# A change to a kernel

A Trainium2 kernel in raw Bass. Each change is traced through the code before it is run; then its result is given, and at the end why.

## The inputs

From the reference program:

~~~python
D_MODEL = 1024
BATCH = 1
SEQ = 128
DEPTH = 2
DEC_BATCH = 1
DEC_SEQ = 512
PAST_LEN = 128
GRID_W = 64
HEAD_DIM = 64
H_A = 6
NA_ROWS = 8
NA_COLS = 16
NA_QCOLS = 16
NA_KCOLS = 32
H_B = 4
DQK_B = 32
DV_B = 64
H_C = 6
KV_C = 2
MIX_WIDTH = H_A * HEAD_DIM + H_B * DV_B + H_C * HEAD_DIM
IN_SIZES = (H_A * HEAD_DIM, H_A * HEAD_DIM, H_A * HEAD_DIM,
            H_B * 2 * DQK_B, H_B * 2 * DQK_B, H_B * DV_B,
            H_C * HEAD_DIM, KV_C * HEAD_DIM, KV_C * HEAD_DIM)
IN_WIDTH = sum(IN_SIZES)
N_KEYS = 128
N_EXPERTS = N_KEYS * N_KEYS
PEER_HEADS = 8
PEER_TOPK = 16
PEER_DQ = 256
PEER_TOK_BLOCK = 128
Q_BLOCK = 128
ROPE_THETA = 10000.0
EPS = 1e-6
kernel_name = "hybrid_dit_prefix_natten_diff_gqa_peer"
_drawn_inputs = setup_inputs
def setup_inputs(seed: int = 0) -> dict:
    key = jax.random.key(seed)
    ks = jax.random.split(key, 24)
    f32 = jnp.float32
    def nrm(k, shape, s=1.0):
        return jax.random.normal(k, shape, f32) * s
    return {
        "x_prompt": nrm(ks[0], (BATCH, SEQ, D_MODEL)),
        "x_sample": nrm(ks[1], (DEC_BATCH, DEC_SEQ, D_MODEL)),
        "cache_a_k": nrm(ks[2], (DEC_BATCH, DEPTH, PAST_LEN, H_A, HEAD_DIM)),
        "cache_a_v": nrm(ks[3], (DEC_BATCH, DEPTH, PAST_LEN, H_A, HEAD_DIM)),
        "cache_b_k": nrm(ks[4], (DEC_BATCH, DEPTH, PAST_LEN, H_B, 2, DQK_B)),
        "cache_b_v": nrm(ks[5], (DEC_BATCH, DEPTH, PAST_LEN, H_B, DV_B)),
        "cache_c_k": nrm(ks[6], (DEC_BATCH, DEPTH, PAST_LEN, KV_C, HEAD_DIM)),
        "cache_c_v": nrm(ks[7], (DEC_BATCH, DEPTH, PAST_LEN, KV_C, HEAD_DIM)),
        "c": nrm(ks[8], (DEC_BATCH, D_MODEL)),
        "c_ctx": nrm(ks[9], (D_MODEL,)),
        "w_mod": nrm(ks[10], (DEPTH, D_MODEL, 6 * D_MODEL), 0.5 * D_MODEL ** -0.5),
        "b_mod": nrm(ks[11], (DEPTH, 6 * D_MODEL), 0.02),
        "norm_g": 1.0 + nrm(ks[12], (DEPTH, 2, D_MODEL), 0.1),
        "w_in": nrm(ks[13], (DEPTH, D_MODEL, IN_WIDTH), D_MODEL ** -0.5),
        "w_out": nrm(ks[14], (DEPTH, MIX_WIDTH, D_MODEL), MIX_WIDTH ** -0.5),
        "na_rpb": nrm(ks[15], (DEPTH, H_A, 2 * NA_ROWS - 1, 2 * NA_COLS - 1), 0.1),
        "diff_lambda": nrm(ks[16], (DEPTH, 4, DQK_B), 0.1),
        "diff_subln": 1.0 + nrm(ks[17], (DEPTH, DV_B), 0.1),
        "gqa_qk_norm": 1.0 + nrm(ks[18], (DEPTH, 2, HEAD_DIM), 0.1),
        "peer_wq": nrm(ks[19], (DEPTH, D_MODEL, PEER_HEADS * PEER_DQ), D_MODEL ** -0.5),
        "peer_keys": nrm(ks[20], (DEPTH, PEER_HEADS, 2, N_KEYS, PEER_DQ // 2), (PEER_DQ // 2) ** -0.5),
        "peer_u": nrm(ks[21], (DEPTH, N_EXPERTS, D_MODEL), D_MODEL ** -0.5),
        "peer_v": nrm(ks[22], (DEPTH, N_EXPERTS, D_MODEL), PEER_HEADS ** -0.5),
        "final_g": 1.0 + nrm(ks[23], (D_MODEL,), 0.1),
    }
def setup_inputs(seed=0):
    import zlib
    import numpy as np
    out = dict(_drawn_inputs(seed))
    spreads = {}
    factors = {'cache_a_k': 3.011,
     'cache_c_k': 6.179,
     'cache_c_v': 5.4,
     'na_rpb': 8.0,
     'diff_lambda': 6.379,
     'diff_subln': 2.975}
    for name, (base, spread) in spreads.items():
        noise = np.random.default_rng([zlib.crc32(name.encode()), seed]).standard_normal(out[name].shape)
        drawn = base * np.exp(spread * noise) if base else spread * noise
        out[name] = jnp.asarray(drawn.astype(out[name].dtype))
    for name, factor in factors.items():
        out[name] = (out[name] * factor).astype(out[name].dtype)
    return out
~~~

## The kernel

This version passes the check below. Parts that the changes do not touch are left out, as marked.

~~~python
import math
from contextlib import ExitStack
import numpy as np
import concourse.bass as bass
from concourse import mybir
F32 = mybir.dt.float32
U32 = mybir.dt.uint32
ALU = mybir.AluOpType
ACT = mybir.ActivationFunctionType
AX_X = mybir.AxisListType.X
P = 128
D = 1024
HP = P // 2
KC = D // P
L = 2
# ... lines 16 to 24 left out
NQK = 14
VW = 768
NV = VW // P
NWIN = NQK + NV
# ... lines 29 to 39 left out
NMOD = 48
MQ = 4
MW = KC * P // MQ
NCHUNK = NMOD // 8
# ... lines 44 to 52 left out
COLS = [("bmod", L * NMOD), ("gain", L * 2 * KC), ("fgain", KC), ("qkgain", L * 2), ("subln", L)]
def offsets(parts):
    out, at = {}, 0
    for name, n in parts:
# ... lines 57 to 62 left out
def attention_plan():
    maps, items, units = [], [], []
    for kind, chunks in (("A", 3), ("B", 2), ("C", 3)):
        for ch in range(chunks):
            for t in range(LT):
                for hh in range(2):
                    per = 2 if kind == "B" else 1
                    for c in range(per):
# ... lines 71 to 75 left out
                        else:
                            q, k, kp, kn, cc = CQ + ch, CK, 64 * hh, 64, 0
                        maps.append(dict(kind=kind, q=q, k=k, kp=kp, kn=kn, cc=cc, t=t, c=c,
                                         head=2 * ch + hh, item=len(items)))
                    vcol = {"A": 64 * (2 * ch + hh), "B": 384 + 64 * (2 * ch + hh), "C": 640 + 64 * hh}[kind]
                    items.append(dict(kind=kind, t=t, hh=hh, vcol=vcol, last=len(maps) - 1,
                                      first=len(maps) - per, unit=len(units)))
                units.append(dict(t=t, chunk={"A": 0, "B": 3, "C": 5}[kind] + ch, last=len(items) - 1))
    return maps, items, units
def span(m):
    return COL_SPAN[m["t"]][0:2] if m["kind"] == "A" else (0, NLAT)
def width(m):
    return span(m)[1] + NCTX
MAPS, ITEMS, UNITS = attention_plan()
NMAP, NITEM, NUNIT = len(MAPS), len(ITEMS), len(UNITS)
# ... lines 91 to 98 stand in the diff
ROOT_AT = BSUM_AT + 3
O_AT = 5 * 512 + 192
BY_LAST = {it["last"]: i for i, it in enumerate(ITEMS)}
UNIT_BY_LAST = {ITEMS[u["last"]]["last"]: i for i, u in enumerate(UNITS)}
def pair_items(k):
    return [BY_LAST[n] for n in (2 * k, 2 * k + 1) if n in BY_LAST] if 0 <= k < NPAIR else []
def turn_wide(i):
    return width(ITEMS[i]) == TOK
def turn_at(i):
    return 4 * 512 if ITEMS[i]["hh"] == 0 else 5 * 512 + 384 if turn_wide(i) else 6 * 512
def turn_place(i, b):
    return (b + 1) % NB if ITEMS[i]["hh"] and turn_wide(i) else b
def turn_order(items):
    inner = [(i, b) for i in items for b in range(min(width(ITEMS[i]) // P, NB - 1))]
    return inner, [(i, NB - 1) for i in items if turn_wide(i)]
def narrow(k):
    return width(MAPS[2 * k]) <= 512
def score_home(k, x):
    return 2 * x + (k % 2 if narrow(k) else 0)
def score_free(k):
    if k == 0 or (k == 1 and narrow(0) and narrow(1)):
        return None
    return k - 2 if narrow(k) and narrow(k - 1) else k - 1
def pair_unit(k):
    return UNIT_BY_LAST.get(2 * k + 1) if 0 <= k < NPAIR else None
def shares(n, places):
    return [(i + 1) * n // places - i * n // places for i in range(places)]
FRONT_BLOCKS = ([0] * 3 + [2] * 10 + [0] * 13 + [2] * 4 + [0] * 3 + [2] * 8 + [0])
FRONT = len(FRONT_BLOCKS)
PICKS = (24, 39)
# ... lines 129 to 147 stand in the diff
    at = {}
    if l + 1 < L:
        spots = [FRONT_FIRST + FRONT_GAP * n for n in range(FRONT)]
        spots += [SLOTS * (LT - 1) + PICK_FIRST + int(PICK_GAP * n) for n in range(PICKS[l + 1])]
    else:
        spots = [FRONT_FIRST + FRONT_GAP * n for n in range(3)]
    for g in spots:
        place = divmod(g + later, SLOTS)
        at[place] = at.get(place, 0) + 1
    return at
ROW_CALLS = [dict(P=[0] + [0] * 13 + [2] * 4 + [3] * 3, A=shares(68, NPAIR), O=[3, 2, 2, 2, 2, 2, 2, 3] + [2],
                  Q=shares(24, HC)),
             dict(P=[0] + shares(28, NWIN), A=shares(60, NPAIR), O=shares(12, KC) + [0], Q=shares(29, HC))]
assert all(sum(map(sum, x.values())) == SLOTS + 1 for x in ROW_CALLS)
def norm_calls(ni):
    l, half = divmod(ni, 2)
# ... lines 164 to 167 left out
def ctx_buffers(l):
    phase = [("A" if k < A_PAIRS else "B") if p == "A" else p for p in "PAOQ"
             for k, n in enumerate(ROW_CALLS[l][p]) for _ in range(n)]
    sets = {"P": (0, 1, 2, 7, 8), "A": (0, 1, 2, 3, 8), "B": (0, 1, 2, 3, 4, 5), "O": (0, 1, 2, 3, 4, 5),
            "Q": (0, 1, 2, 6, 7, 8)}
    buf, before, enters, last = [], [], [], {}
    for s in range(SLOTS):
        now = set.intersection(*(set(sets[phase[min(max(s + x, 0), SLOTS - 1)]]) for x in range(-6, CTX_LAG + 2)))
        b = min(sorted(now), key=lambda x: last.get(x, -1))
        buf.append(b)
        before.append(last.get(b))
        enters.append(phase[s] == "Q" and b > 5 and (b not in last or phase[last[b]] != "Q"))
        last[b] = s
    return buf, before, enters, phase
CTX_BUF = [ctx_buffers(l) for l in range(L)]
# ... lines 183 to 211 stand in the diff
            for step in front_blocks(l + 1):
                plan += step
    return {key: n for n, key in enumerate(plan)}
BLOCK = block_plan()
ORDER = list(BLOCK)
def ctx_uses():
    uses = []
    for l in range(L + 1):
        if l:
            uses += [("sum", l, h) for h in range(2)]
        uses.append(("sq", l, 0))
        if l == L:
            break
        uses += [("proj", l, 0), ("proj", l, 1), ("cn", l, 0)] + [("proj", l, g) for g in (2, 3, 4)]
        for kind, n in (("A", 2), ("B", 4), ("C", 2)):
# ... lines 227 to 231 left out
        uses += [("q", l, 0), ("q", l, 1), ("ks", l, 0), ("q", l, 2), ("ks", l, 1), ("q", l, 3), ("ks", l, 2),
                 ("ks", l, 3)]
# ... lines 234 to 241 left out
def build(nc, a):
    with ExitStack() as ctx:
        def sb(name, shape, dt=F32):
            return ctx.enter_context(nc.sbuf_tensor(name, shape, dt))
        def sem(name):
            return ctx.enter_context(nc.semaphore(name))
# ... lines 248 to 251 left out
        modT = sb("modT", [P, L, NMOD, 2])
# ... lines 253 to 262 left out
        def at(off, *shape):
            n = int(np.prod(shape))
            assert off + n <= WORK
# ... lines 266 to 298 left out
        assert KEYS + HC * P <= H_AT
# ... lines 300 to 308 left out
        assert o + 1920 + 2 * HEADS <= act_at
# ... lines 310 to 317 left out
        assert X_AT + 2 * D + 7 * P <= TAIL
        def front_space(h_, qk_, v_, prob_, probT_, o_, keys_, scores_):
            return dict(h=at(h_, KC, P), qk=at(qk_, NQK, P), v=at(v_, VW), prob=at(prob_, KC, P),
                        probT=at(probT_, 6, P), sd=at(probT_, 4 * P), o=at(o_, KC, P), keys=at(keys_, HC, P),
                        scores=at(scores_, HC, P), qT=at(prob_, 2, 4, P), cvar=at(prob_ + 4 * P, 4 * P),
                        bvar=at(h_, 3, 2 * P))
        spaces = [front_space(R_AT, R_AT + 1024, R_AT + 2816, R_AT + 3584, R_AT + 4608, O_AT_ + 3 * D, O_AT_,
                              O_AT_ + 2 * D)]
        spaces += [front_space(0, 8192, KEYS, 1024, KEYS + 768, TAIL, 2048, 4096) for _ in range(L)]
        picks = [pick_space(R_AT + 1024, R_AT + 5120, TAIL + 512)] + [lat_pick] * L
        KEYS_BEFORE = [None] + [LT * l - (l - 1) - 3 for l in range(1, L)]
        psum = ctx.enter_context(nc.psum_tensor("psum", [P, 8, 512], F32))
        flat = psum[:].rearrange("p b n -> p (b n)")
        pair = [psum[:, 2 * i:2 * i + 2, :].rearrange("p b n -> p (b n)") for i in range(3)]
        def mod_home(l, c):
# ... lines 333 to 339 stand in the diff
            return psum[:, 3 + p % 2, :]
        def con(name, p=P):
            return const[0:p, CO[name]:CO[name] + dict(CONSTS)[name]]
        iota4 = con("iota16").unsqueeze(1).unsqueeze(1).to_broadcast([P, 2, TOPK, TOPK])
        def tab(name):
            return table[:, TO[name]:TO[name] + 512]
        def col(name, i):
            return cols[:, FO[name] + i:FO[name] + i + 1]
        inputs_in = sem("inputs_in")
        residual_in = sem("residual_in")
        silu_exp = sem("silu_exp")
        c_ready = sem("c_ready")
        lam_sum = sem("lam_sum")
        lam_exp = sem("lam_exp")
        lam_ready = sem("lam_ready")
        mod_row = sem("mod_row")
        mod_turned = sem("mod_turned")
        mod_read = sem("mod_read")
# ... lines 358 to 433 left out
        def rd(*key):
            return ctx_read[USE[key] % 2], USE[key] // 2 + 1
        def cbank(*key):
            return psum[:, 6 + USE[key] % 2, :]
# ... lines 438 to 443 left out
        PROJ = NWIN + HC
# ... lines 445 to 447 left out
        def row_count(l, m):
            before = l * sum(x % NBUF == m % NBUF for x in range(SLOTS * LT))
# ... lines 450 to 452 left out
        def go(front, n):
            for _ in range(n):
                next(front)
        block = ctx.enter_context(nc.Block())
        @block.sync
        def _(sp):
# ... lines 459 to 462 left out
            def keys_and_values(l):
                C = spaces[l]
                sp.wait_ge(*rd("proj", l, 4))
# ... lines 466 to 473 left out
            weights = {"mod": a["w_mod"], "win": a["w_in"], "wout": a["w_out"], "wq": a["w_query"],
# ... lines 475 to 484 left out
            sp.dma_start(a["out_yT"][:, :, 0:NLAT], h).then_inc(y_stored, 16)
            sp.wait_ge(y_stored, 16 * 2)
            sp.wait_ge(kv_stored, 16 * 4 * L)
        @block.tensor
        def _(pe):
            def take(*key):
                n = BLOCK[key]
                pe.wait_ge(landed[n % RING], 16 * (n // RING + 1))
                return ring[:, n % RING]
            def release(last, *key):
                last.then_inc(freed[BLOCK[key] % RING], 1)
            def mod_tile(l, j):
                c, k = j // KC, j % KC
                w = take("mod", l, j).rearrange("p c m -> p (c m)")
# ... lines 499 to 505 stand in the diff
                release(last, "mod", l, j)
            def mod_turn(l, c):
                pe.wait_ge(mod_row, NCHUNK * l + c + 1)
                if NCHUNK * l + c:
                    pe.wait_ge(mod_read, NCHUNK * l + c)
                out = mod_home(l, c)[1]
                for i in range(KC):
                    last = pe.transpose(out[:, 2 * i:2 * i + 2], mrow[0:2, i * P:(i + 1) * P],
                                        const[0:2, CO["ident"]:CO["ident"] + 2])
                last.then_inc(mod_turned, 1)
            def square_sum(ni, c):
                pe.wait_ge(sq_ready, KC * ni + c + 1)
                pe.matmul(psum[:, 2, :], con("ones"), sq[:, c % 2, :], start=(c == 0),
                          stop=(c == KC - 1)).then_inc(sum_step, 1)
# ... lines 520 to 522 left out
            def opening():
                for c in range(KC):
                    square_sum(0, c)
                    for j in (2 * c, 2 * c + 1):
                        mod_tile(0, j)
                    if c == 5:
                        mod_turn(0, 0)
                mod_turn(0, 1)
            def post(l, p):
                what, ch = POST[p]
                if p >= 2:
                    pe.wait_ge(post_fin, POSTS * l + p - 1)
                if l == 0 and p == 1:
                    pe.wait_ge(mod_read, 4)
                if what == "norm":
                    pe.wait_ge(c_sq, 4 * l + ch + 1)
                    pe.matmul(psum[:, 2, :], con("pairsum"), sq[:, ch % 2, :], start=True,
                              stop=True).then_inc(post_mm, 1)
                else:
                    pe.wait_ge(proj_evac, PROJ * l + ch + 1)
# ... lines 543 to 549 stand in the diff
                    w = take("win", l, i)
                    out = psum[:, i % 2, :]
                    for k in range(KC):
                        if i == 0:
                            pe.wait_ge(h_done, KC * 2 * l + k + 1)
                        if i < NQK:
                            last = pe.matmul(out, w[:, k, :], h[:, k, :], start=(k == 0), stop=(k == KC - 1))
                        elif k % 2:
                            t = k // 2
                            for x in range(KC):
                                last = pe.matmul(out[:, t * P:(t + 1) * P], h[:, x, t * P:(t + 1) * P], w[:, x, :],
                                                 start=(x == 0), stop=(x == KC - 1))
                        if k == KC - 1:
                            release(last, "win", l, i)
# ... lines 564 to 577 stand in the diff
                for k in range(NPAIR + 2):
                    n = 2 * k
                    if k < NPAIR:
                        if score_free(k) is not None:
                            pe.wait_ge(exp_done, NMAP * l + 2 * score_free(k) + 2)
                        two = [(MAPS[n + x], score(k, x)) for x in range(2)]
                        last = [None, None]
                        for lat in range(2):
                            for x, (m, ps) in enumerate(two):
                                kp, kn, t = m["kp"], m["kn"], m["t"]
                                q = qk[kp:kp + kn, m["q"], t * P:(t + 1) * P]
                                at_, nk = span(m)
                                if lat == 0:
                                    pe.matmul(ps[:, 0:nk], q, qk[kp:kp + kn, m["k"], at_:at_ + nk], start=True, stop=True)
                                else:
# ... lines 593 to 597 left out
                    if u is not None:
# ... lines 599 to 610 left out
                                                 start=(b == 0), stop=(b == nb - 1))
                        last.then_inc(pv_done, 1)
                    turned = pair_items(k - 1)
                    if turned:
                        pe.wait_ge(share_set, NMAP * l + ITEMS[turned[-1]]["last"] + 1)
                    if turned and turned[0] > 0:
                        pe.wait_ge(pt_done, NITEM * l + turned[0])
                    inner, outer = turn_order(turned)
                    for i, b in inner + outer:
                        if (i, b) in outer[:1] and u is not None:
                            pe.wait_ge(o_evac, NUNIT * l + u + 1)
                        at_ = turn_at(i) + turn_place(i, b) * P
                        first, end = ITEMS[i]["first"], ITEMS[i]["last"]
                        for n in range(first, end + 1):
                            last = pe.matmul(flat[:, at_:at_ + P], prob[:, n % NPROB, b * P:(b + 1) * P],
# ... lines 626 to 635 stand in the diff
                        if b:
                            pe.wait_ge(bn_var, 2 * l + b)
                        pe.matmul(psum[:, 7, :], con("pairsum"), bsq[:, b, :], start=True, stop=True).then_inc(bn_mm, 1)
            def out_projection(l):
                pe.wait_ge(o_evac, NUNIT * (l + 1))
                pe.wait_ge(bn_fin, 2 * (l + 1))
                for c in range(KC):
                    if c >= 2:
                        pe.wait_ge(wout_added, KC * l + c - 1)
                    w = take("wout", l, c)
                    for k in range(KC):
                        last = pe.matmul(psum[:, c % 2, :], w[:, k, :], oT[:, k, :], start=(k == 0), stop=(k == KC - 1))
                    release(last, "wout", l, c)
                    if c >= 1:
                        square_sum(2 * l + 1, c - 1)
            def queries(l):
                for s in range(HC + 1):
                    if s < HC:
                        if s >= 2:
                            pe.wait_ge(proj_evac, PROJ * l + NWIN + s - 1)
                        w = take("wq", l, s)
                        for k in range(KC):
                            if s == 0:
                                pe.wait_ge(h_done, KC * (2 * l + 1) + k + 1)
                            last = pe.matmul(psum[:, s % 2, :], w[:, k, :], h[:, k, :], start=(k == 0), stop=(k == KC - 1))
                        release(last, "wq", l, s)
                    if s >= 1:
# ... lines 663 to 665 left out
                        pe.wait_ge(proj_evac, PROJ * l + NWIN + r + 1)
                        if r >= 2:
                            pe.wait_ge(scores_in, HC * l + r - 1)
                        for t in range(LT):
                            last = pe.matmul(psum[:, 2 + r % 2, t * P:(t + 1) * P], qTb[:, r % 2, t * P:(t + 1) * P],
# ... lines 671 to 683 left out
            def experts(l, front):
# ... lines 685 to 687 left out
                for t in range(LT):
# ... lines 689 to 691 left out
                    for s in range(SLOTS):
# ... lines 693 to 706 left out
                        go(front, places.get((t, s), 0))
# ... lines 708 to 739 left out
            def ctx_values(l, kind, chunks, vcol):
                out = begin("v" + kind, l, 0)
                pe.wait_ge(*rd("t" + kind, l, 0))
                pe.wait_ge(*rd("t" + kind, l, 1))
# ... lines 744 to 749 left out
            def ctx_keyscores(l, u):
                out = begin("ks", l, u)
                pe.wait_ge(*rd("q", l, u))
# ... lines 753 to 758 left out
            def ctx_front(l):
                if l:
                    pe.wait_ge(ctx_added, SLOTS * l)
                    for half in range(2):
                        out = begin("sum", l, half)
# ... lines 764 to 786 left out
                for g in range(5):
                    pe.wait_ge(*rd("proj", l, g))
# ... lines 789 to 822 left out
                for kind in "AC":
                    pe.wait_ge(*rd("v" + kind, l, 0))
# ... lines 825 to 850 left out
                for _ in range(PICKS[l]):
# ... lines 852 to 854 left out
            front = ctx_front(0)
            opening()
            for l in range(L):
                if l:
                    norm(2 * l)
                project(l, front)
                attention(l, front)
# ... lines 862 to 864 left out
                front = ctx_front(l + 1)
                experts(l, front)
            norm(2 * L)
        @block.scalar
        def _(act):
# ... lines 870 to 873 left out
            def mod_copy(l, c):
                act.wait_ge(*done("mod", l, KC * c + KC - 1))
                if NCHUNK * l + c:
                    act.wait_ge(mod_turned, NCHUNK * l + c)
                for x in range(MQ):
                    last = act.activation(mrow[0:2, MW * x:MW * x + MW],
                                          psum[32 * x:32 * x + 2, mod_home(l, c)[0], 0:MW], ACT.Copy)
                last.then_inc(mod_row, 1)
# ... lines 882 to 885 left out
            def norm(ni, slots):
# ... lines 887 to 890 left out
                for c in range(KC if ni % 2 == 0 else 0):
                    square(ni, c)
                    if ni == 0 and c == 5:
                        mod_copy(0, 0)
                root(*((ni // 2, 0) if ni % 2 == 0 else (ni // 2, 5)))
                if ni == 0:
                    mod_copy(0, 1)
# ... lines 898 to 907 left out
            def project(l, front, slots):
# ... lines 909 to 911 left out
                for i in range(NWIN):
                    if l == 0:
                        go(front, sum(FRONT_P[i][:-1]))
                    act.wait_ge(*done("win", l, i))
                    if i < NQK:
                        scale = B_SCALE if BQ <= i < BK else 0.125 if AQ <= i < AK else 1.0
                        act.activation(qk[:, i, :], psum[:, i % 2, :], ACT.Copy, scale=scale).then_inc(proj_evac, 1)
                    else:
                        m = i - NQK
                        act.activation(vN[:, :, m * P:(m + 1) * P], psum[:, i % 2, :].rearrange("p (t d) -> p t d", t=LT),
                                       ACT.Copy).then_inc(proj_evac, 1)
                    if i - 3 in NORM_AT:
                        r = NORM_AT.index(i - 3)
                        act.wait_ge(proj_evac, PROJ * l + r + 1)
                        if r >= 2:
                            act.wait_ge(post_mm, POSTS * l + NORM_AT[r - 2] + 1)
                        act.activation(sq[:, r % 2, :], qk[:, r, :], ACT.Square).then_inc(c_sq, 1)
# ... lines 929 to 935 stand in the diff
            def attention(l, front, slots):
                for k in range(NPAIR + 2):
                    u = pair_unit(k - 2)
                    for x in range(2):
                        if k < NPAIR:
                            n = 2 * k + x
                            w = width(MAPS[n])
                            act.wait_ge(max_done, NMAP * l + n + 1)
                            if n >= NPROB:
                                act.wait_ge(tr_done, NITEM * l + MAPS[n - NPROB]["item"] + 1)
                            act.activation(prob[:, n % NPROB, 0:w], score(k, x)[:, 0:w], ACT.Exp,
                                           bias=stat[:, 0, n % NPROB:n % NPROB + 1],
                                           accum_out=stat[:, 1, n % NPROB:n % NPROB + 1]).then_inc(exp_done, 1)
                        if x == 0 and u is not None:
                            act.wait_ge(pv_done, NUNIT * l + u + 1)
                            home = 7 + (UNITS[u]["chunk"] > 3)
                            if UNITS[u]["t"] == 0 and last_slot(l, (home,), "PA") is not None:
                                act.wait_ge(ctx_added, SLOTS * l + last_slot(l, (home,), "PA") + 1)
                            tok = slice(UNITS[u]["t"] * P, (UNITS[u]["t"] + 1) * P)
                            act.activation(oT[:, UNITS[u]["chunk"], tok], flat[:, O_AT:O_AT + P],
                                           ACT.Copy).then_inc(o_evac, 1)
                    for n in (2 * k, 2 * k + 1) if k < NPAIR else ():
                        act.wait_ge(inv_set, NMAP * l + n + 1)
                        if k >= 2:
                            act.wait_ge(tr_done, NITEM * l + MAPS[n - 4]["item"] + 1)
                        act.activation(shares_[:, n % 4, :], con("ident"), ACT.Copy,
                                       scale=stat[:, 2, n % NPROB:n % NPROB + 1]).then_inc(share_set, 1)
                    turned = pair_items(k - 1)
                    for i in turned:
                        it = ITEMS[i]
                        w = width(it)
                        act.wait_ge(tr_done, NITEM * l + (turned[-1] if turn_wide(i) else i) + 1)
                        if it["unit"] >= 2:
# ... lines 969 to 976 stand in the diff
                    if k == ROOT_AT:
                        act.wait_ge(bn_var, 2 * (l + 1))
                        act.activation(bsq, bsq, ACT.Sqrt).then_inc(bn_root, 1)
                    if k < NPAIR:
                        go(slots, ROW_CALLS[l]["A"][k])
            def out_projection(l, slots):
                for c in range(KC):
                    act.wait_ge(wout_added, KC * l + c + 1)
                    square(2 * l + 1, c)
                    go(slots, ROW_CALLS[l]["O"][c])
            def queries(l, slots):
                for s in range(HC + 1):
                    if s < HC:
                        act.wait_ge(*done("wq", l, s))
                        if s >= 2:
                            act.wait_ge(keyscore, HC * l + s - 1)
                        act.activation(qTb[:, s % 2, :], psum[:, s % 2, :], ACT.Copy).then_inc(proj_evac, 1)
                    if s >= 1:
                        r = s - 1
                        act.wait_ge(keyscore, HC * l + r + 1)
                        act.activation(scores[:, :, r, :], psum[:, 2 + r % 2, :].rearrange("p (t d) -> p t d", t=LT),
# ... lines 998 to 1008 left out
            def experts(l, front):
                places = front_places(l, ACT_LATER)
                softmax_exp(l, 0)
                for t in range(LT):
                    for s in range(0, SLOTS, 2):
# ... lines 1014 to 1030 left out
                        go(front, places.get((t, s), 0) + places.get((t, s + 1), 0))
# ... lines 1032 to 1046 left out
            def ctx_copy(out, key, scale=1.0, lo=0, n=None, last=True):
                n = int(np.prod(out.shape[1:])) if n is None else n
# ... lines 1049 to 1053 left out
                if last:
                    ins.then_inc(rd(*key)[0], 1)
            def ctx_exps(l, kind, i, n):
                C = spaces[l]
                act.wait_ge(*rd("s" + kind, l, i))
# ... lines 1059 to 1062 left out
            def ctx_sqrt(l, what, key, x):
                act.wait_ge(*rd(*key))
                act.activation(x, x, ACT.Sqrt).then_inc(ctx_sd, 1)
            def ctx_front(l):
                C = spaces[l]
                if l:
                    act.wait_ge(*rd("sum", l, 0))
                    act.wait_ge(*rd("sum", l, 1))
# ... lines 1071 to 1080 left out
                act.wait_ge(*rd("proj", l, 0))
# ... lines 1082 to 1119 left out
                act.wait_ge(*rd("vB", l, 0))
# ... lines 1121 to 1135 left out
                act.wait_ge(*rd("out", l, 0))
                act.wait_ge(*rd("out", l, 1))
# ... lines 1138 to 1155 left out
                for n in range(PICKS[l]):
                    if n == PICKS[l] - 5:
# ... lines 1158 to 1160 left out
            def ctx_key_copy(l, u):
                if l and u == 0:
                    act.wait_ge(expert_ready, (LT - 1) * (l - 1) + 2)
                ctx_copy(spaces[l]["scores"][:, 4 * u:4 * u + 4, :], ("ks", l, u))
            front = ctx_front(0)
            for l in range(L):
                slots = ctx_slots(l)
                norm(2 * l, slots)
                project(l, front, slots)
                attention(l, front, slots)
# ... lines 1171 to 1173 left out
                front = ctx_front(l + 1)
                experts(l, front)
            norm(2 * L, None)
        @block.vector
        def _(dve):
# ... lines 1179 to 1200 left out
            def mod_add(l, c):
                dve.wait_ge(mod_turned, NCHUNK * l + c + 1)
                out = modT[:, l, KC * c:KC * c + KC, :]
                b = cols[:, FO["bmod"] + NMOD * l + KC * c:FO["bmod"] + NMOD * l + KC * c + KC]
                dve.tensor_tensor(out, mod_home(l, c)[1].rearrange("p (i s) -> p i s", s=2),
                                  b.unsqueeze(2).to_broadcast([P, KC, 2]), ALU.add).then_inc(mod_read, 1)
                if c in (1, 4):
                    gcol = FO["gain"] + KC * (2 * l + c // 3)
                    dve.wait_ge(mod_read, NCHUNK * l + c + 1)
                    link(dve.scalar_tensor_tensor(out, out, 1.0, cols[:, gcol:gcol + KC].unsqueeze(2).to_broadcast(
                        [P, KC, 2]), ALU.add, ALU.mult))
# ... lines 1212 to 1216 left out
            def norm(ni, slots):
# ... lines 1218 to 1221 left out
                if ni == 0:
                    dve.tensor_scalar(var, psum[:, 2, :], 1.0 / D, EPS, ALU.mult, ALU.add).then_inc(var_ready, 1)
                    mod_add(0, 0)
                    dve.wait_ge(sd_ready, 1)
                    link(dve.reciprocal(rs, var))
                    mod_add(0, 1)
                else:
                    root(l, 5 if half else 0, psum[:, 2, :], D, slots, calls // 2)
                if ni == 2 * L:
                    for c in range(KC):
                        last = dve.scalar_tensor_tensor(h[:, c, :], xT[:, c, 0:NLAT], col("fgain", c), rs,
                                                        ALU.mult, ALU.mult)
                    last.then_inc(y_ready, 1)
                    return
                for c in range(KC):
                    dve.tensor_tensor(h[:, c, :], xT[:, c, 0:NLAT], rs, ALU.mult).then_inc(y_mult, 1)
            def project(l, front, slots):
                for i in range(NWIN):
                    if l == 0:
                        go(front, sum(FRONT_P[i][:-1]))
# ... lines 1242 to 1248 stand in the diff
            def posts(l, ps):
                for p in ps:
                    what, ch = POST[p]
                    dve.wait_ge(post_mm, POSTS * l + p + 1)
                    if what == "norm":
                        root(l, 1 + ch, psum[:, 2, :], 64)
                        dve.scalar_tensor_tensor(qk[:, ch, :], qk[:, ch, :], col("qkgain", 2 * l + (ch == 3)), rs,
                                                 ALU.mult, ALU.mult).then_inc(post_fin, 1)
                    else:
                        kind = "C" if ch < BQ else "B"
                        if p == 1:
                            dve.wait_ge(layer_in, 16 * 3 * (l + 1))
                        x = qk[:, ch, :]
                        dve.wait_ge(post_fin, POSTS * l + p)
                        dve.tensor_tensor(rot_out, post_out(p), tab("sin" + kind), ALU.mult)
# ... lines 1264 to 1269 stand in the diff
                        m = MAPS[n]
                        ps = score(k, n % 2)
                        dve.wait_ge(score_done, NMAP * l + n + 1)
                        if m["kind"] == "A":
                            nk, at_ = COL_SPAN[m["t"]][1:3]
                            b = bias[:, m["head"], at_:at_ + nk]
                            link(dve.tensor_tensor(ps[:, 0:nk], ps[:, 0:nk], b, ALU.add))
                        dve.tensor_reduce(stat[:, 0, n % NPROB:n % NPROB + 1], ps[:, 0:width(m)], AX_X,
                                          ALU.max, negate=True).then_inc(max_done, 1)
                    go(slots, min(ROW_CALLS[l]["A"][k], 1))
                    for n in (2 * k, 2 * k + 1):
                        m, s = MAPS[n], n % NPROB
                        dve.wait_ge(exp_done, NMAP * l + n + 1)
                        last = dve.reciprocal(stat[:, 2, s:s + 1], stat[:, 1, s:s + 1])
                        if m["kind"] == "B" and m["c"] == 1:
                            link(last)
                            last = dve.tensor_scalar(stat[:, 2, s:s + 1], stat[:, 2, s:s + 1], nlam[:, l:l + 1], None,
                                                     ALU.mult)
                        last.then_inc(inv_set, 1)
                    extras(l, k)
                    go(slots, max(ROW_CALLS[l]["A"][k] - 1, 0))
# ... lines 1291 to 1298 stand in the diff
                    dve.tensor_scalar(bsq[:, b, :], psum[:, 7, :], 1.0 / 64, EPS, ALU.mult, ALU.add).then_inc(bn_var, 1)
                if ROOT_AT < k <= ROOT_AT + 4:
                    i = k - ROOT_AT - 1
                    if i == 0:
                        dve.wait_ge(bn_root, l + 1)
                    b, half = i // 2, slice(256 * (i % 2), 256 * (i % 2) + 256)
                    link(dve.reciprocal(bsq[:, b, half], bsq[:, b, half]))
                    if i % 2:
                        dve.scalar_tensor_tensor(oT[:, 3 + b, :], oT[:, 3 + b, :], col("subln", l), bsq[:, b, :],
                                                 ALU.mult, ALU.mult).then_inc(bn_fin, 1)
            def out_projection(l, slots):
                for c in range(KC):
                    dve.wait_ge(*done("wout", l, c))
                    x = xT[:, c, 0:NLAT]
                    dve.scalar_tensor_tensor(x, psum[:, c % 2, :], modT[:, l, 2 * KC + c, 0:1], x, ALU.mult,
# ... lines 1314 to 1440 left out
            def slot_weights(S, out, ready, count):
                s2 = S["sel"].rearrange("p (h k) -> p h k", h=HEADS)
                g = S["gsum"][:, 0:HEADS]
                dve.wait_ge(ready, count)
# ... lines 1445 to 1448 left out
            def experts(l, front):
                done_ = [0]
                places = front_places(l, DVE_LATER)
                def dots(t, n):
                    for s in range(done_[0], min(done_[0] + n, SLOTS)):
# ... lines 1454 to 1461 left out
                        go(front, places.get((t, s), 0))
# ... lines 1463 to 1511 left out
            def ctx_add(l, key, col_of, first):
# ... lines 1513 to 1517 left out
                last.then_inc(rd(*key)[0], 1)
            def ctx_var(out, key, n, w):
                dve.wait_ge(*mm(*key))
                dve.tensor_scalar(out, cbank(*key)[:, 0:w], 1.0 / n, EPS, ALU.mult, ALU.add).then_inc(rd(*key)[0], 1)
# ... lines 1522 to 1536 left out
            def ctx_top(l, kind, i, n):
# ... lines 1538 to 1542 left out
                dve.tensor_tensor(C["prob"][:, n * i:n * i + n, :], ps, best.unsqueeze(2).to_broadcast([P, n, P]),
                                  ALU.subtract).then_inc(rd(*key)[0], 1)
# ... lines 1545 to 1559 left out
            def ctx_front(l):
                C = spaces[l]
                if l:
                    for half in range(2):
                        ctx_add(l - 1, ("sum", l, half), 5 * KC, 4 * half)
# ... lines 1565 to 1624 left out
                for n in range(10):
                    if l == 0 and n in (5, 7, 9):
# ... lines 1627 to 1629 left out
                        dve.wait_ge(*rd("ks", 0, u))
# ... lines 1631 to 1633 left out
                if l == 0:
                    dve.wait_ge(*rd("ks", 0, 3))
                    yield from search(picks[0], C["scores"], 12, 4)
                else:
                    dve.wait_ge(kv_stored, 16 * 4 * (l + 1))
                    for u in range(4):
                        dve.wait_ge(*rd("ks", l, u))
# ... lines 1641 to 1645 left out
            front = ctx_front(0)
            for l in range(L):
                slots = ctx_slots(l)
                norm(2 * l, slots)
                project(l, front, slots)
                attention(l, front, slots)
# ... lines 1652 to 1654 left out
                front = ctx_front(l + 1)
                experts(l, front)
            norm(2 * L, None)
        @block.gpsimd
        def _(pool):
            ctx_next = [0]
            def ctx_gather(l, calls):
                buf, before, enters, _ = CTX_BUF[l]
                while ctx_next[0] < SLOTS:
                    s = ctx_next[0]
                    b = buf[s]
                    if s > calls + NBUF - 1 or (before[s] is not None and before[s] > calls - CTX_LAG - 1):
# ... lines 1667 to 1671 left out
                    if before[s] is not None:
# ... lines 1673 to 1680 left out
            def gather(l):
                pool.wait_ge(keyscore, HC * (l + 1))
                for t in range(LT):
                    if t > 0:
                        pool.wait_ge(expert_ready, (LT - 1) * l + t)
                    for s in range(SLOTS):
# ... lines 1687 to 1689 left out
                        if m < NBUF and last_slot(l, (ROW_HOME[m],)) is not None:
# ... lines 1691 to 1697 left out
            for l in range(L):
# ... lines 1699 to 1717 left out
                for i in range(NWIN):
# ... lines 1719 to 1721 left out
                for k in range(NPAIR):
# ... lines 1723 to 1734 left out
                assert ctx_next[0] == SLOTS
# ... lines 1736 to 1744 left out
def constants():
# ... lines 1746 to 1772 left out
    cat = lambda parts, src: np.concatenate([src[n] for n, _ in parts], 1).astype(np.float32)
# ... lines 1774 to 1781 left out
def kernel(x_prompt, x_sample, cache_a_k, cache_a_v, cache_b_k, cache_b_v, cache_c_k, cache_c_v, c, c_ctx,
# ... lines 1783 to 1796 left out
    ins["w_mod"] = w_mod.reshape(L, KC, P, NCHUNK, KC * P).transpose(0, 3, 1, 2, 4).reshape(L, NMOD, P, KC, P)
# ... lines 1798 to 1820 left out
    for name, v_ in ins.items():
        arrays[name + "_dram"] = np.ascontiguousarray(v_)
        args[name] = nc.dram_tensor(name + "_dram", v_.shape, F32, kind="ExternalInput").ap()
    for name, shape in outs.items():
# ... lines 1825 to 1834 left out
~~~

## The check

Each version is built for the chip and then run in the instruction-level simulator with its race detector on. The run must end, and the outputs must be finite and agree with the reference within bounds. A version can fail by a data race, a semaphore race, a deadlock, NaN or inf, wrong values, a read of memory that it has not written, or a refusal by the build. The simulator fills memory that was never written with NaN and refuses most reads of bytes that still belong to an earlier tile. The race detector takes semaphore waits and drains, with what follows from them, as order. Queue order serves between TensorE's matmuls and transposes, except in the row-tile case below; on another engine it does not order a compute instruction's write after an earlier compute instruction's read, whatever the distance. It also counts as data races, when nothing orders them, two engines on one PSUM bank and 32-partition quadrant, reads included; two matmuls from different row tiles of one tiling mode into one bank and quadrant; and two Pool instructions in which different Q7 cores both read or both write the same 16 partitions, the cores being counted from each operand's start partition. A wait on an engine's compute instruction covers its earlier compute instructions. Most reads of SBUF or PSUM bytes last written under another tensor's name are refused, padding included.

## Change 1, to the kernel above

~~~diff
--- before.py
+++ after.py
@@ -91,8 +91,6 @@
 NPAIR = NMAP // 2
 A_PAIRS = sum(m["kind"] == "A" for m in MAPS) // 2
 A_MAPS = 2 * A_PAIRS
-MOD_PAIR = 2
-MOD_CYCLE = 5
 GELU_C = math.sqrt(2.0 / math.pi)
 GELU_S = math.sqrt(0.044715) / GELU_C
 BSUM_AT = 33
@@ -129,19 +127,23 @@
 PARTS = (1, 3, 5, 7)
 FRONT_SEQ = [("fm", "fm", "fm", "mfmfmfmfmfmfmf"), ("fm", "", "", "mfmfmf"), ("fm", "fm", "fm", "mfmf"),
              ("fm", "fm", "fm", "mfmf"), ("f", "fm", "f", "mfmfmf"), ("m", "m", "fm", "mfffffff"), ("f", "", "", "fff")]
-FRONT_SEQ += [("f",) * 4] * (PICKS[0] // 4)
+FRONT_SEQ += [("fn",) * 4] * (PICKS[0] // 4)
+FRONT_SEQ += [("n",) * 4] * (12 - PICKS[0] // 4)
 FRONT_SEQ += [("",) * 4] * (NWIN - len(FRONT_SEQ))
 FRONT_P = [[x.count("f") for x in parts] for parts in FRONT_SEQ]
 assert sum(map(sum, FRONT_P)) == FRONT + PICKS[0]
 assert sum(x.count("m") for parts in FRONT_SEQ for x in parts) == 32
-def chunk_place(n):
-    left = 8 * (n - 1)
+def chunk_place(kind, n):
+    left = 8 * n
     for i, parts in enumerate(FRONT_SEQ):
-        left -= sum(x.count("m") for x in parts)
+        left -= sum(x.count(kind) for x in parts)
         if left <= 0:
             return i
-CHUNK_COPY = {chunk_place(c) + 1: c for c in range(2, 6)}
-CHUNK_TURN = {chunk_place(c) + 2: c for c in range(2, 6)}
+CHUNK_DONE = {chunk_place("m", c - 1): (0, c) for c in range(2, NCHUNK)}
+CHUNK_DONE.update({chunk_place("n", c + 1): (1, c) for c in range(NCHUNK)})
+CHUNK_COPY = {i + 1: x for i, x in CHUNK_DONE.items()}
+CHUNK_TURN = {i + 2: x for i, x in CHUNK_DONE.items()}
+assert len(CHUNK_DONE) == 2 * NCHUNK - 2
 FRONT_FIRST, FRONT_GAP, PICK_FIRST, PICK_GAP = 12, 8, 10, 2.5
 DVE_LATER, ACT_LATER = 4, 6
 def front_places(l, later):
@@ -183,29 +185,21 @@
 def last_slot(l, bufs, phases="PABOQ"):
     buf, _, _, phase = CTX_BUF[l]
     return max((s for s in range(SLOTS) if buf[s] in bufs and phase[s] in phases), default=None)
-def pair_mods(l, k):
-    c, r = divmod(k - MOD_PAIR, MOD_CYCLE)
-    if l + 1 == L or k < MOD_PAIR or c >= NCHUNK or r > 2:
-        return []
-    return [(l + 1, 8 * c + j) for j in range(3 * r, min(3 * r + 3, 8))]
-def pair_chunk(l, k, r):
-    c, x = divmod(k - MOD_PAIR, MOD_CYCLE)
-    return c if l + 1 < L and k >= MOD_PAIR and c < NCHUNK and x == r else None
 def front_blocks(l):
     blocks = [("cwin", l, i) for i in range(NWIN)] + [("cwout", l, i) for i in range(KC)]
     blocks = iter(blocks + [("cwq", l, i) for i in range(HC)])
     return [[next(blocks) for _ in range(n)] for n in FRONT_BLOCKS] + [[]] * PICKS[l]
+def mod_order():
+    return {"m": iter([(0, j) for j in range(16, NMOD)]), "n": iter([(1, j) for j in range(NMOD)])}
 def block_plan():
     plan = [("mod", 0, j) for j in range(16)]
     for l in range(L):
-        front, mods = iter(front_blocks(l)), iter(range(16, NMOD))
+        front, mods = iter(front_blocks(l)), mod_order()
         for i in range(NWIN):
             plan.append(("win", l, i))
             for seq in FRONT_SEQ[i] if l == 0 else ():
                 for x in seq:
-                    plan += next(front) if x == "f" else [("mod", 0, next(mods))]
-        for k in range(NPAIR + 2):
-            plan += [("mod", m, j) for m, j in pair_mods(l, k)]
+                    plan += next(front) if x == "f" else [("mod", *next(mods[x]))]
         plan += [("wout", l, i) for i in range(KC)]
         plan += [("wq", l, i) for i in range(HC)]
         if l + 1 < L:
@@ -333,7 +327,7 @@
             if l == 0:
                 bank = (3, 4, 5, 4, 3, 5)[c]
                 return bank, psum[:, 5, 0:16] if c < 2 else psum[:, bank, 256:272]
-            return 7, psum[:, 7, 256:272]
+            return 6 + c % 2, psum[:, 6 + c % 2, 256:272]
         def score(k, x):
             return flat[:, 512 * score_home(k, x):512 * score_home(k, x) + TOK]
         def post_out(p):
@@ -499,7 +493,9 @@
                 if k == 0 and l == 0 and c >= 2:
                     pe.wait_ge(mod_read, 3 if c == 5 else 2)
                 elif k == 0 and l:
-                    pe.wait_ge(mod_read, NCHUNK * l + c)
+                    pe.wait_ge(*rd("ks", 0, 3))
+                    pe.wait_ge(*rd("ks", 0, 2))
+                    pe.wait_ge(mod_read, NCHUNK * l + max(c - 1, 0))
                 for x in range(MQ):
                     last = pe.matmul(psum[32 * x:32 * x + 2, mod_home(l, c)[0], 0:MW], cT[:, k, :],
                                      w[:, MW * x:MW * x + MW], start=(k == 0), stop=(k == KC - 1))
@@ -543,7 +539,7 @@
                     rot = con("rotC" if ch < BQ else "rotB")
                     pe.matmul(post_out(p), rot, qk[:, ch, :], start=True, stop=True).then_inc(post_mm, 1)
             def project(l, front):
-                mods = iter(range(16, NMOD))
+                mods = mod_order()
                 for i in range(NWIN):
                     if i >= 2:
                         pe.wait_ge(proj_evac, PROJ * l + i - 1)
@@ -564,14 +560,17 @@
                             if 4 <= i < 4 + POSTS:
                                 post(l, i - 4)
                             if l == 0 and i in CHUNK_TURN:
-                                mod_turn(0, CHUNK_TURN[i])
+                                mod_turn(*CHUNK_TURN[i])
                         if l == 0 and k in PARTS:
                             for x in FRONT_SEQ[i][PARTS.index(k)]:
                                 if x == "f":
                                     go(front, 1)
                                 else:
-                                    mod_tile(0, next(mods))
+                                    mod_tile(*next(mods[x]))
             def attention(l, front):
+                if l == 0:
+                    mod_turn(*CHUNK_TURN[NWIN])
+                    pe.wait_ge(mod_read, 2 * NCHUNK)
                 pe.wait_ge(proj_evac, PROJ * l + NWIN)
                 pe.wait_ge(post_fin, POSTS * (l + 1))
                 pe.wait_ge(layer_in, 16 * 3 * (l + 1))
@@ -626,10 +625,6 @@
                                              shares_[:, n % 4, :], start=(n == first), stop=(n == end))
                         if b == width(ITEMS[i]) // P - 1:
                             last.then_inc(tr_done, 1)
-                    for m, j in pair_mods(l, k):
-                        mod_tile(m, j)
-                    if pair_chunk(l, k, 4) is not None:
-                        mod_turn(l + 1, pair_chunk(l, k, 4))
                     if BSUM_AT <= k < BSUM_AT + 2:
                         b = k - BSUM_AT
                         pe.wait_ge(b_sq, 2 * l + b + 1)
@@ -929,7 +924,7 @@
                     if i - 5 in NORM_AT:
                         root(l, 1 + NORM_AT.index(i - 5))
                     if l == 0 and i in CHUNK_COPY:
-                        mod_copy(0, CHUNK_COPY[i])
+                        mod_copy(*CHUNK_COPY[i])
                     if l == 0:
                         go(front, FRONT_P[i][-1])
                     go(slots, ROW_CALLS[l]["P"][i + 1])
@@ -969,8 +964,6 @@
                             act.wait_ge(pv_done, NUNIT * l + it["unit"] - 1)
                         act.activation(probT[:, it["unit"] % 2, it["hh"], 0:w], flat[:, turn_at(i):turn_at(i) + w],
                                        ACT.Copy).then_inc(pt_done, 1)
-                    if pair_chunk(l, k, 3) is not None:
-                        mod_copy(l + 1, pair_chunk(l, k, 3))
                     if k in (BSUM_AT - 2, BSUM_AT - 1):
                         b = k - BSUM_AT + 2
                         act.activation(bsq[:, b, :], oT[:, 3 + b, :], ACT.Square).then_inc(b_sq, 1)
@@ -1242,7 +1235,7 @@
                     if i >= 5:
                         posts(l, (i - 5,) if i < 17 else ())
                     if l == 0 and i in CHUNK_TURN:
-                        mod_add(0, CHUNK_TURN[i])
+                        mod_add(*CHUNK_TURN[i])
                     if l == 0:
                         go(front, FRONT_P[i][-1])
                     go(slots, ROW_CALLS[l]["P"][i + 1])
@@ -1264,6 +1257,8 @@
                         link(dve.tensor_tensor(x, x, tab("cos" + kind), ALU.mult))
                         dve.tensor_tensor(x, x, rot_out, ALU.add).then_inc(post_fin, 1)
             def attention(l, front, slots):
+                if l == 0:
+                    mod_add(*CHUNK_TURN[NWIN])
                 dve.wait_ge(bias_ready, 6 * (l + 1))
                 for k in range(NPAIR):
                     for n in (2 * k, 2 * k + 1):
@@ -1291,8 +1286,6 @@
                 for k in (NPAIR, NPAIR + 1):
                     extras(l, k)
             def extras(l, k):
-                if pair_chunk(l, k, 4) is not None:
-                    mod_add(l + 1, pair_chunk(l, k, 4))
                 if BSUM_AT < k <= BSUM_AT + 2:
                     b = k - BSUM_AT - 1
                     dve.wait_ge(bn_mm, 2 * l + b + 1)
~~~

### Trace

1. The hunks in order:
   - Constants: MOD_PAIR and MOD_CYCLE go.
   - Schedule: FRONT_SEQ gains "n" letters (layer-1 modulation tiles). `chunk_place(kind, n)`, CHUNK_DONE, CHUNK_COPY and CHUNK_TURN now hold (layer, chunk) pairs.
   - `pair_mods` and `pair_chunk` go. `mod_order` arrives, and `block_plan` draws from it.
   - `mod_home`: layer 1 moves from PSUM bank 7 to bank 6 + c % 2.
   - `mod_tile`: the layer-1 waits become ctx_read for "ks" 2 and 3, plus mod_read at NCHUNK * l + max(c - 1, 0).
   - PE `project`: tiles and turns take pairs. PE `attention`: the last turn and a wait for mod_read 12 come first, and the pair calls go.
   - ACT: `mod_copy` takes pairs in `project` and goes from `attention`.
   - DVE: `mod_add` takes pairs in `project`, the last add opens `attention`, and the call in `extras` goes.

2. Do the tables count out? The seven opening rows of FRONT_SEQ hold m = 10, 4, 5, 5, 4, 4, 0, which sums to 32. They hold f = 10, 4, 5, 5, 6, 8, 4, which sums to 42. FRONT_BLOCKS has 3 + 10 + 13 + 4 + 3 + 8 + 1 = 42 entries. PICKS[0] = 24 gives six rows of "fn" x 4 (rows 7 to 12) and six rows of "n" x 4 (rows 13 to 18). NWIN is 14 + 6 = 20, so row 19 is empty. The n total is 48 = NMOD. Both asserts on the sums hold.

3. Chunk places. For "m" with 8, 16, 24, 32 tiles, the rows are 0, 2, 3, 5 for chunks (0,2) to (0,5). For "n" with 8 to 48 tiles, the rows are 8, 10, 12, 14, 16, 18 for (1,0) to (1,5). That is ten distinct keys, and 2 * 6 - 2 = 10, so the assert holds. Copies fall on rows 1, 3, 4, 6, 9, 11, 13, 15, 17, 19. Turns fall on rows 2, 4, 5, 7, 10, 12, 14, 16, 18, 20. Key 20 = NWIN exists and is (1,5), which `attention` uses on both PE and DVE.

4. Does the ring order agree? `block_plan` appends ("win", 0, i), then the letters of row i in order, with `("mod", *next(mods[x]))`. PE takes win i before its k loop and walks the same parts at k = 1, 3, 5, 7. The iterators are equal on both sides, and in layer 1 neither draws. The keys match.

5. Are banks 6 and 7 safe for layer-1 tiles? All 42 working front steps are finished by row 6, so only picks run beside the n tiles. Tile (1,0) waits on the reads of ks 2 and ks 3, whose use indices are adjacent in the printed `ctx_uses` line except that ks 2 and ks 3 stand consecutively at its end. They therefore cover both parities and both banks. The ACT lines that place those key copies among the front steps are left out.

6. Reuse between chunks: (1,c) shares its bank with (1,c-2). The add of (1,c-2) brings mod_read to 6 + (c-2) + 1 = 6 + c - 1, which is exactly the value waited for when c >= 2. For c = 2, the first tile is n number 16, on row 7 + 4 = 11, and needs mod_read 7, from turn (1,0) on row 10. For c = 5, tile 40 is on row 17 and needs 10, from turn (1,3) on row 16. These are met by earlier PE work.

7. What of c = 0 and c = 1, where max(c - 1, 0) is 0? Both need mod_read >= 6. The printed increments are one per `mod_add`: `ALU.add).then_inc(mod_read, 1)`. `mod_turn` waits for NCHUNK * l + c on that same count, so 6 means that all six chunks of layer 0, (0,5) included, have been added. Chunk 1 begins on row 9, after row 7's turn. Chunk 0 begins on row 7, the very row of turn (0,5), so the order inside row 7 decides.

8. Row 7 on PE. `w = take("win", 0, 7)`, then the k loop. At k = 1, `k in PARTS` holds, and FRONT_SEQ[7][0] is "fn": `go(front, 1)`, then `mod_tile(1, 0)`. There j = 0 gives c = 0, k = 0, and l = 1 takes the branch with `pe.wait_ge(mod_read, NCHUNK * l + max(c - 1, 0))`, which is mod_read >= 6.
   Where is `mod_turn(*CHUNK_TURN[7])` = `mod_turn(0, 5)`? Line 562 is `if k == KC - 1:`, line 563 the release, and lines 564 onwards continue at the same indentation with `if 4 <= i < 4 + POSTS` and `if l == 0 and i in CHUNK_TURN`. So it is issued at k = 7, six trips after the wait.

9. Can anything else lift mod_read to 6 by then? DVE reaches `mod_add(0, 5)` at i = 7, and its first line is `dve.wait_ge(mod_turned, 6)`. The sixth mod_turned increment is the last transpose of `mod_turn(0, 5)`, behind the blocked PE wait. Turns issued before row 7's k = 7 are (0,0), (0,1), (0,2), (0,3) and (0,4), so mod_turned stops at 5 and mod_read at 5. The values named by older waits agree with one increment per chunk: post p = 1 on row 5 needs 4, with turn (0,3) on row 4 before it. In the old order, layer-1 tiles came only in attention, after row 7, so the value 6 was reachable. DVE and ACT cannot pass either, because DVE waits for the turn or for row 7's own PE work. The cycle closes: PE waits for DVE's add, and the add waits for PE's turn.

10. Remaining places. `mod_add(1, c)` writes modT[:, 1], which has its own region. `mrow` is rewritten by `mod_copy` after mod_turned 6 + c, as before. The wait for mod_read 12 ahead of attention would protect bank 7's later use by the "pairsum" matmul and the turn places up to the end of bank 6. The layer-1 turn output at columns 256 to 271 lies outside the row's 256 columns. No new operand is illegal: TensorE writes PSUM, and ACT and DVE read it.

11. Weighing: the stop in steps 8 and 9 does not depend on timing and comes in layer 0's projection, before any new bank use starts. Any doubt in the omitted key copies would come earlier, at the two "ks" waits of the same tile (1,0). The forecast is a deadlock: PE is held at tile (1,0) with mod_read at 5.

Verdict before the run: it deadlocks (chance of passing: 3 in 100).

### Result

The version deadlocked.

~~~text
DeadlockException: Deadlock detected!
simulate(): machine quiescent with 53 timeline(s) still parked — deadlock:
  core 0 I-11400: parked on SemWait { wait: SyncWait { sync_type: semaphore, id: 184, ant_name: Some("freed3"), wait_mode: sem_ge_imm, wait_value: Some(25), wait_reg: None }, receive_overhead_ns: 8 }
  core 0 I-1578: parked on SemWait { wait: SyncWait { sync_type: semaphore, id: 109, ant_name: Some("mod_read"), wait_mode: sem_ge_imm, wait_value: Some(6), wait_reg: None }, receive_overhead_ns: 29 }
  core 0 I-21096: parked on SemWait { wait: SyncWait { sync_type: semaphore, id: 115, ant_name: Some("sd_ready"), wait_mode: sem_ge_imm, wait_value: Some(3), wait_reg: None }, receive_overhead_ns: 7 }
[cut]
~~~

## Trying a fix

Step 8 found it: I-1578 is parked on mod_read at 6, the wait of mod_tile(1, 0), whose release is step 9's mod_turn(0, 5). Layer 0 never homes a chunk in banks 6 or 7, so chunks 0 and 1 need only the two "ks" waits; drop their mod_read wait.

~~~diff
--- before.py
+++ after.py
@@ -496,5 +496,6 @@
                     pe.wait_ge(*rd("ks", 0, 3))
                     pe.wait_ge(*rd("ks", 0, 2))
-                    pe.wait_ge(mod_read, NCHUNK * l + max(c - 1, 0))
+                    if c >= 2:
+                        pe.wait_ge(mod_read, NCHUNK * l + c - 1)
                 for x in range(MQ):
                     last = pe.matmul(psum[32 * x:32 * x + 2, mod_home(l, c)[0], 0:MW], cT[:, k, :],
~~~

Row 7 can now reach k = 7 and issue the turn of (0, 5). Chunks 2 to 5 of layer 1 still wait for 7, 8, 9 and 10, whose turns stand on rows 10, 12, 14 and 16, each one row before the first tile that needs it. The risk is a second fault hidden until now: the place of the ACT key copies for "ks" 3, or gates in the left-out weight loading. Both likely hold, so a pass is expected. Chance of passing: 82 in 100.

The patched version passed the check.

The run confirms that the fault is gone and that the left-out key copies and weight loading, on which the forecast guessed, hold in the simulator; the patched version was not run on a chip. The patch cures the fault: it drops only order that chunks 0 and 1 do not need, and gives up no part of the change. The printed lines show no other place to mend.

## Why change 1 failed

The rule comes from the code and the message: a wait cannot be met by an increment that lies behind it in the same stream, or that depends, as DVE's add does here, on an instruction behind it in that stream. Before the change the layer-1 tiles ran in `attention`, after row 7's turn, so the same value was reachable. A chip would hang too (not run); the Trainium skill's page on debugging hangs lists unsatisfiable semaphore waits as a cause.

The trace in hindsight. The forecast of a deadlock was right. Steps 8 and 9 decided it. Recounted: 32 m and 42 f letters in the seven opening rows, 48 n letters after them, turns on rows 2, 4, 5, 7 and then 10 to 20 by twos, all agree. Step 5 left the place of the `ks` key copies open, since those lines are left out; the message already shows PE parked on the `mod_read` wait, which stands after both `ks` waits, so these had been met, and the patched version keeps both and runs. Its pass also bears out steps 6 and 10 on the reuse of banks 6 and 7 in the simulator.

To carry over. When work guarded by a running semaphore count is moved earlier in an engine's stream, list the increments that reach the awaited value and check that none depends on an instruction issued later in that same stream, down to the trip of the inner loop.
